# A change to a kernel

A Trainium2 kernel in Tile for eight cores. Each change is traced through the code before it is run; then its result is given, and at the end why.

## The inputs

From the reference program:

~~~python
D_MODEL = 1024
BATCH = 1
SEQ = 2048
DEPTH = 2
CTX_LEN = 256
GRID_W = 64
MIX = D_MODEL
BRANCH_W = MIX // 4
Q_BLOCK = 128
ROPE_THETA = 10000.0
EPS = 1e-6
DA_HEADS = 4
DA_QK = BRANCH_W // (2 * DA_HEADS)
DA_V = BRANCH_W // DA_HEADS
GQ_HEADS = 4
GQ_KV_HEADS = 2
GQ_HD = BRANCH_W // GQ_HEADS
SG_GROUPS = 4
SG_CHUNK = 128
GLA_HEADS = 4
GLA_DV = BRANCH_W // GLA_HEADS
GLA_DK = GLA_DV // 2
GLA_RANK = 16
GLA_NORMALIZER = 16.0
GLA_CHUNK = 32
IN_SIZES = (
    DA_HEADS * 2 * DA_QK, DA_HEADS * 2 * DA_QK, DA_HEADS * DA_V, BRANCH_W,
    GQ_HEADS * GQ_HD, GQ_KV_HEADS * GQ_HD, GQ_KV_HEADS * GQ_HD, BRANCH_W,
    BRANCH_W, BRANCH_W, BRANCH_W,
    GLA_HEADS * GLA_DK, GLA_HEADS * GLA_DK, GLA_HEADS * GLA_DV, BRANCH_W,
    GLA_RANK, GLA_RANK,
)
P_IN = sum(IN_SIZES)
kernel_name = "hybrid_parallel_heads_flow_backbone"
~~~

The reference program's inputs, by name, type and shape, before any split over the cores:

~~~text
x: bfloat16 [1, 2048, 1024]
c: bfloat16 [1, 1024]
ctx: bfloat16 [1, 256, 1024]
c_ctx: bfloat16 [1024]
ada_w: bfloat16 [2, 1024, 3072]
ada_b: bfloat16 [2, 3072]
norm_g: bfloat16 [2, 1024]
w_in: bfloat16 [2, 1024, 3360]
da_lq1: bfloat16 [2, 32]
da_lk1: bfloat16 [2, 32]
da_lq2: bfloat16 [2, 32]
da_lk2: bfloat16 [2, 32]
da_subln_g: bfloat16 [2, 64]
gq_qnorm_g: bfloat16 [2, 64]
gq_knorm_g: bfloat16 [2, 64]
sg_ln_g: bfloat16 [2, 256]
sg_ln_b: bfloat16 [2, 256]
sg_w: bfloat16 [2, 4, 128, 128]
sg_b: bfloat16 [2, 4, 128]
gla_w2_f: bfloat16 [2, 16, 128]
gla_b_f: bfloat16 [2, 128]
gla_w2_b: bfloat16 [2, 16, 128]
gla_b_b: bfloat16 [2, 128]
gla_norm_g: bfloat16 [2, 64]
w_out: bfloat16 [2, 1024, 1024]
final_norm_g: bfloat16 [1024]
~~~

## The kernel

This version passes the check below. Parts that the changes do not touch are left out, as marked.

~~~python
import math
import ml_dtypes
import numpy as np
import concourse.bass as bass
from concourse import mybir
F32 = mybir.dt.float32
F16 = mybir.dt.float16
BF = mybir.dt.bfloat16
ACTF = mybir.ActivationFunctionType
ALU = mybir.AluOpType
AX = mybir.AxisListType
GROUPS = [list(range(8))]
EPS = 1e-6
WAY8 = ("core_a", "core_b", "hbm")
def input_shard_spec():
    return {
        "x": (None, WAY8, None),
        "ctx": (None, WAY8, None),
        "ada_w": (None, None, WAY8),
        "ada_b": (None, WAY8),
    }
def _tables():
    def angles(dim):
        h = dim // 2
        inv = (10000.0 ** (-np.arange(0, h, 2, dtype=np.float32) / np.float32(h))).astype(np.float32)
        tok = np.arange(2048)
        rows = (tok // 64).astype(np.float32)
        cols = (tok % 64).astype(np.float32)
        ang = np.zeros((dim, 2048), np.float32)
        nf = h // 2
        for d in range(dim):
            pos = rows if d < h else cols
            ang[d] = pos * inv[(d % h) % nf]
        return ang
    def rot(dim):
        h = dim // 2
        nf = h // 2
        r = np.zeros((128, 128), np.float32)
        for b in range(128 // dim):
            for half in range(2):
                for i in range(nf):
                    a = b * dim + half * h + i
                    c = a + nf
                    r[c, a] = -1.0
                    r[a, c] = 1.0
        return r
    trig = np.zeros((8, 128, 4, 288), np.float32)
    for k, dim in enumerate((32, 64)):
        ang = np.tile(angles(dim), (128 // dim, 1))
# ... lines 50 to 90 left out
OFF = dict(aq=0, ak=256, av=512, az=768, bq=1024, bk=1280, bv=1408, bz=1536, cu=1792, cv=2048,
           cz=2304, dq=2560, dk=2688, dv=2816, dz=3072, dr=3328)
WGROUPS = dict(k3=((256, 512), (1280, 1408)), v3=((512, 768), (1408, 1536)), cv=((2048, 2304),),
               aq=((0, 256),), bq=((1024, 1280),), dqk=((2560, 2816),), dzr=((3072, 3360),), dv=((2816, 3072),),
               z1=((768, 1024), (1536, 1664)), z2=((1664, 1792), (2304, 2560)), cu=((1792, 2048),))
WTAG = dict(z1="k3", z2="v3", cu="cv")
def kernel(tc, ins, outs):
    nc = tc.nc
    V, S, G, T = nc.vector, nc.scalar, nc.gpsimd, nc.tensor
    out = outs[0]
    trig_np, seg_np, m16_np, gmask_np, bd_np, scan_np = _tables()
    trig_d = nc.inline_tensor(trig_np, name="trigtab")
    seg_d = nc.inline_tensor(seg_np, name="segtab")
    m16_d = nc.inline_tensor(m16_np, name="m16tab")
    gm_d = nc.inline_tensor(gmask_np, name="gmasktab")
    bd_d = nc.inline_tensor(bd_np, name="bdtab")
    scan_d = nc.inline_tensor(scan_np, name="scantab")
    S.preload_act_table_set("natural_log_exp_and_others")
    pid = nc.sync.partition_id()
    from contextlib import ExitStack
    ET = mybir.EngineType
    with ExitStack() as es:
        cp = es.enter_context(tc.sbuf_pool(name="const", bufs=1))
        wk = es.enter_context(tc.sbuf_pool(name="work", bufs=2))
        pb = es.enter_context(tc.psum_pool(name="pb", bufs=3))
        pw = es.enter_context(tc.psum_pool(name="pw", bufs=1))
        pv = es.enter_context(tc.psum_pool(name="pv", bufs=1))
        es.enter_context(tc.manual_schedule(engines={ET.PE, ET.Activation, ET.DVE, ET.Pool, ET.SP}))
        def wt(shape, dt=F32):
            return pw.tile(shape, dt, name="wt", tag="w")
        def ot(shape, dt=F32):
            return pv.tile(shape, dt, name="ot", tag="o")
        def bt():
            return pb.tile([128, 2, 512], F32, name="bt", tag="b")
        m16 = cp.tile([128, 9, 128], F16, name="m16")
        ident = m16[:, 0, :]
        NR = 72
        Kg = cp.tile([128, 8, 6, 288], F16, name="Kg")
        vec = cp.tile([128, 128], BF, name="vec")
        V.memset(vec[:], 0.0)
        xtok = wk.tile([128, 2, 1024], BF, name="xtok", tag="gl", bufs=1)
        ctok = wk.tile([32, 1024], BF, name="ctok", tag="SS", bufs=1)
        adaw = cp.tile([128, 2, 8, 384], BF, name="adaw", tag="Vg")
        nc.sync.dma_start(out=m16[:, 0, :], in_=m16_d[0])
        nc.sync.dma_start(out=vec[0:8, :], in_=ins["c"][0].rearrange("(a b) -> a b", b=128))
        nc.sync.dma_start(out=vec[8:16, :], in_=ins["c_ctx"].rearrange("(a b) -> a b", b=128))
        nc.sync.dma_start(out=vec[40:46, :], in_=ins["ada_b"].rearrange("l (a b) -> (l a) b", b=128))
        nc.sync.dma_start(out=vec[16:32, :], in_=ins["norm_g"].rearrange("l (a b) -> (l a) b", b=128))
        nc.sync.dma_start(out=vec[32:40, :], in_=ins["final_norm_g"].rearrange("(a b) -> a b", b=128))
        nc.sync.dma_start(out=xtok[:], in_=ins["x"][0].rearrange("(t p) d -> p t d", p=128))
        nc.sync.dma_start(out=adaw[:, 0], in_=ins["ada_w"][0].rearrange("(k p) c -> p k c", p=128))
        nc.sync.dma_start(out=ctok[:], in_=ins["ctx"][0])
        nc.sync.dma_start(out=adaw[:, 1], in_=ins["ada_w"][1].rearrange("(k p) c -> p k c", p=128))
        identb = cp.tile([128, 128], BF, name="identb")
        V.tensor_copy(identb[:], ident)
        wtiles = {}
        def load_w(l, names, gate=False):
            src = ins["w_in"][l].rearrange("(k p) c -> p k c", p=128)
            for nm in names:
                parts = WGROUPS[nm]
                n = sum(b - a for a, b in parts)
                t = cp.tile([128, 8, n], BF, name="w_" + nm, tag="w_" + WTAG.get(nm, nm))
                if gate:
                    G.memset(t[0:1, 0, 0:1], 0.0)
                o = 0
                for a, b in parts:
                    nc.sync.dma_start(out=t[:, :, o:o + b - a], in_=src[:, :, a:b])
                    for c in range(a, b, 32):
                        wtiles[(l, c)] = (t, o + c - a)
                    o += b - a
        def wcol(l, c0, n):
            t, o = wtiles[(l, c0)]
            return lambda k: t[:, k, o:o + n]
        trig = cp.tile([128, 4, 288], F32, name="trig")
        segm = cp.tile([128, 2, 8], F32, name="segm")
        gmask = cp.tile([128, 2, 128], F16, name="gmask")
        scanm = cp.tile([128, 592], BF, name="scanm")
        w2 = cp.tile([32, 2, 2, 128], BF, name="w2")
        V.memset(w2[:], 0.0)
        lamv = wk.tile([128, 4, 64], BF, name="lamv", tag="oa", bufs=1)
        lnv = cp.tile([128, 2, 2, 256], BF, name="lnv")
        sgb = cp.tile([1, 2, 4, 128], BF, name="sgb")
        sgbc = cp.tile([1, 4, 32], BF, name="sgbc")
        sgw = wk.tile([128, 2, 4, 128], BF, name="sgw", tag="dall", bufs=1)
        sgwc = cp.tile([32, 4, 128], BF, name="sgwc")
        onesb = cp.tile([128, 128], BF, name="onesb")
        V.memset(onesb[:], 1.0)
        epst = cp.tile([128, 1], F32, name="epst")
        V.memset(epst[:], EPS)
        onesf = cp.tile([128, 16], F32, name="onesf")
        V.memset(onesf[:], 1.0)
        bdb = cp.tile([128, 128], BF, name="bdb")
# ... lines 183 to 185 left out
        def late_loads():
            load_w(0, ("cv",), gate=True)
            for i, nm in enumerate(("sg_ln_g", "sg_ln_b")):
                nc.sync.dma_start(out=lnv[:, :, i, :], in_=ins[nm][:].unsqueeze(0).broadcast_to([128, 2, 256]))
            for i, nm in enumerate(("da_lq1", "da_lk1", "da_lq2", "da_lk2")):
                nc.sync.dma_start(out=lamv[:, i, :],
                                  in_=ins[nm].rearrange("l d -> (l d)").unsqueeze(0).broadcast_to([128, 64]))
            nc.sync.dma_start(out=sgw[:], in_=ins["sg_w"].rearrange("l g i j -> i l g j"))
            nc.sync.dma_start(out=sgb[:], in_=ins["sg_b"][:].unsqueeze(0))
            own = (pid % 4) * 32
            nc.sync.dma_start(out=sgwc[:], in_=ins["sg_w"][0][:, bass.ds(own, 32), :].rearrange("g i j -> i g j"))
            nc.sync.dma_start(out=sgbc[:], in_=ins["sg_b"][0:1, :, bass.ds(own, 32)])
            nc.sync.dma_start(out=gmask[:], in_=gm_d[:])
            nc.sync.dma_start(out=segm[:], in_=seg_d[bass.ds(pid, 1)].rearrange("a p b f -> (a p) b f"))
        kgf = Kg[:].rearrange("p r u f -> p (r u f)").bitcast(F32)
        one2 = float(np.array([1.0, 1.0], np.float16).view(np.float32)[0])
        G.memset(kgf[:, 3456:6912], one2)
        vecT = cp.tile([128, NR], F32, name="vecT")
        def vec_part(r0, r1, d0):
            vps = ot([128, NR], BF)
            T.transpose(vps[:, 0:r1 - r0], vec[r0:r1, :], identb[r0:r1, r0:r1])
            V.tensor_copy(vecT[:, d0:d0 + r1 - r0], vps[:, 0:r1 - r0])
        vec_part(0, 48, 0)
        sce = cp.tile([128, 16], F32, name="sce")
        S.activation(sce[:], vecT[:, 0:16], ACTF.Abs)
        S.activation(sce[:], sce[:], ACTF.Exp, scale=-1.0)
        S.activation(sce[:], sce[:], ACTF.Ln, bias=1.0)
        V.scalar_tensor_tensor(out=sce[:], in0=vecT[:, 0:16], scalar=0.0, in1=sce[:], op0=ALU.min, op1=ALU.subtract)
        S.activation(sce[:], sce[:], ACTF.Exp)
        sc16 = cp.tile([128, 8, 2], F16, name="sc16")
        V.tensor_tensor(out=sc16[:].rearrange("p k v -> p v k"), in0=vecT[:, 0:16].rearrange("p (v k) -> p v k", v=2),
                        in1=sce[:].rearrange("p (v k) -> p v k", v=2), op=ALU.mult)
        xT = cp.tile([128, 8, 288], F32, name="xT")
        sq = wk.tile([128, 8, 288], BF, name="sq", tag="sz", bufs=1)
        def sq_step(c, n):
            S.activation(sq[:, c, 0:n], xT[:, c, 0:n], ACTF.Square)
        def ones_step(ps, c, n):
            T.matmul(ps[:, 0:n], lhsT=onesb[:], rhs=sq[:, c, 0:n], start=(c == 0), stop=(c == 7))
        def rstd_fin(ps, n):
            r = wk.tile([128, 288], F32, name="rstd", tag="grs", bufs=1)
            S.activation(r[:, 0:n], ps[:, 0:n], ACTF.Ln, scale=1.0 / 1024, bias=epst[:])
            S.activation(r[:, 0:n], r[:, 0:n], ACTF.Exp, scale=-0.5)
            return r
        msend = cp.tile([128, 2, 6], F32, name="msend")
        def mod_part(l):
            mps = wt([128, 3, 2])
            for j in range(3):
                for k in range(8):
                    T.matmul(mps[:, j, :], lhsT=adaw[:, l, k, j * 128:(j + 1) * 128], rhs=sc16[:, k, :],
                             start=(k == 0), stop=(k == 7))
            V.tensor_tensor(out=msend[:, l].rearrange("p (a v) -> p a v", v=2), in0=mps[:],
                            in1=vecT[:, 40 + 3 * l:43 + 3 * l].unsqueeze(2).broadcast_to([128, 3, 2]), op=ALU.add)
        mall = cp.tile([128, 2, 8, 6], F32, name="mall")
        modv = cp.tile([128, 2, 24, 2], F32, name="modv")
        amul = cp.tile([128, 2, 8, 2], F32, name="amul")
        def mod_fin(l):
            V.tensor_copy(modv[:, l].rearrange("p (r j) v -> p r (j v)", r=8), mall[:, l])
            for v in range(2):
                V.scalar_tensor_tensor(out=amul[:, l, :, v], in0=modv[:, l, 8:16, v], scalar=1.0,
                                       in1=vecT[:, 16 + 8 * l:24 + 8 * l], op0=ALU.add, op1=ALU.mult)
        def warm(n):
            b = bt()
            for i in range(n):
                T.matmul(b[:, i % 2, :], lhsT=m16[:, 0, :], rhs=Kg[:, 0, 0:2, 0:256], start=True, stop=True)
        mod_block = ExitStack()
        mod_part(0)
        cc = mod_block.enter_context(tc.collective(replica_groups=GROUPS, shared_outs=[mall[:, 0]], sems=1))
        cc.remote_dma_broadcast_einops(mall[:, 0], msend[:, 0], remote_sem=cc.sems[0], repeat="R p f -> S p R f")
        load_w(0, ("k3",), gate=True)
        nc.sync.dma_start(out=m16[:, 1:9, :], in_=m16_d[1:9].rearrange("a p f -> p a f"))
        nc.sync.dma_start(out=trig[:], in_=trig_d[bass.ds(pid, 1)].rearrange("a p b f -> (a p) b f"))
        load_w(0, ("v3",))
        for i, nm in enumerate(("da_subln_g", "gq_qnorm_g", "gq_knorm_g", "gla_norm_g")):
            nc.sync.dma_start(out=vec[64 + 2 * i:66 + 2 * i, :].rearrange("l (h d) -> l h d", h=2),
                              in_=ins[nm][:].unsqueeze(1).broadcast_to([2, 2, 64]))
        nc.sync.dma_start(out=vec[72:74, :], in_=ins["gla_b_f"][:])
        nc.sync.dma_start(out=vec[74:76, :], in_=ins["gla_b_b"][:])
        load_w(0, ("bq", "aq", "dzr", "dqk"))
        nc.sync.dma_start(out=scanm[:], in_=scan_d[:])
        for d, nm in enumerate(("gla_w2_f", "gla_w2_b")):
            nc.sync.dma_start(out=w2[16 * d:16 * d + 16, :, d, :], in_=ins[nm].rearrange("l a b -> a l b"))
        load_w(0, ("dv",))
        V.memset(kgf[:, 0:3456], one2)
        pss = ot([128, 288])
        for c2 in range(4):
            b = bt()
            for i in range(2):
                c = 2 * c2 + i
                bb = b[:, i, 0:144].bitcast(BF)
                for t in range(2):
                    T.transpose(bb[:, t * 128:(t + 1) * 128], xtok[:, t, c * 128:(c + 1) * 128], identb[:])
                T.transpose(bb[:, 256:288], ctok[:, c * 128:(c + 1) * 128], identb[0:32, 0:32])
            V.tensor_copy(xT[:, 2 * c2:2 * c2 + 2, :], b[:, :, 0:144].bitcast(BF))
            for i in range(2):
                sq_step(2 * c2 + i, 288)
        mod_part(1)
        for c in range(8):
            ones_step(pss, c, 288)
        rs = rstd_fin(pss, 288)
        warm(9)
        kps = cp.tile([128, 6, 288], F16, name="kps")
        vsend = cp.tile([128, 2, 6, 65], F16, name="vsend")
        G.memset(vsend[:, :, :, 64:65], 1.0)
        vcs = cp.tile([32, 390], F16, name="vcs")
        vns = cp.tile([32, 256], F16, name="vns")
        G.memset(vcs[:].rearrange("p (u e) -> p u e", e=65)[:, :, 64:65], 1.0)
        Kc = cp.tile([128, 6, 256], F16, name="Kc")
        Vg = cp.tile([128, 8, 2, 390], F16, name="Vg", tag="Vg")
        Vc = cp.tile([128, 2, 390], F16, name="Vc")
        qda = cp.tile([128, 4, 288], F16, name="qda")
        qgq = cp.tile([128, 2, 2, 288], F16, name="qgq")
        mt = [cp.tile([128, 3, 128], F16, name=f"mt{u}") for u in range(4)]
        mt = [mt[0], mt[1], mt[0], mt[1], mt[2], mt[3]]
        vcd = [nc.dram_tensor(f"vcd{l}", [8, 32, 390], F16) for l in range(2)]
        vnd = nc.dram_tensor("vnd", [8, 32, 256], F16)
        sbd = cp.tile([128, 2, 8, 4, 64], F16, name="sbd")
        sinbd = cp.tile([128, 2, 2, 4, 64], F16, name="sinbd")
        qeb = cp.tile([128, 2, 4, 288], BF, name="qeb")
        neglam = cp.tile([128, 2], F32, name="neglam")
        sgwT = cp.tile([128, 2, 4, 128], F16, name="sgwT")
        sgwcT = cp.tile([128, 4, 32], F16, name="sgwcT")
        subg = cp.tile([128, 2], F32, name="subg")
        def late_compute(take, free):
            lamt = wk.tile([128, 2, 2, 32], F32, name="lamt", tag="t1")
# ... lines 310 to 312 left out
            lams = cp.tile([128, 2, 2], F32, name="lams")
            V.tensor_reduce(out=lams[:], in_=lamt[:], axis=AX.X, op=ALU.add)
            yield
            S.activation(lams[:], lams[:], ACTF.Exp)
            yield
            for l in range(2):
                li = 0.8 - 0.6 * math.exp(-0.3 * l)
                V.scalar_tensor_tensor(out=neglam[:, l:l + 1], in0=lams[:, 1, l:l + 1], scalar=-li,
                                       in1=lams[:, 0, l:l + 1], op0=ALU.add, op1=ALU.subtract)
                V.tensor_scalar(out=subg[:, l:l + 1], in0=vecT[:, 48 + l:49 + l], scalar1=1.0 - li, scalar2=None,
                                op0=ALU.mult)
                yield from take()
                ps = wt([128, 4, 128], BF)
                for g in range(4):
                    T.transpose(ps[:, g, :], sgw[:, l, g, :], identb[:])
                yield
                V.tensor_copy(sgwT[:, l], ps[:])
                free()
            yield from take()
            ps = wt([128, 4, 32], BF)
            for g in range(4):
                T.transpose(ps[:, g, :], sgwc[:, g, :], identb[0:32, 0:32])
            yield
            V.tensor_copy(sgwcT[:], ps[:])
            free()
            yield
        cc.wait_inc(cc.sems[0], 16, acquire=[mall[:, 0]])
        mod_block.close()
        mod_fin(0)
        for l in range(2):
            ctxq = l == 0
            NQ = 288 if ctxq else 256
            TT = 3 if ctxq else 2
            def proj(ps_ap, c0, n1):
                wf = wcol(l, c0, 128)
                for k in range(8):
                    T.matmul(ps_ap, lhsT=wf(k), rhs=hT[:, k, 0:n1], start=(k == 0), stop=(k == 7))
            def proj_tok(ps_ap, t, c0, n):
                wf = wcol(l, c0, n)
                t0, tn = (t * 128, 128) if t < 2 else (256, 32)
                for k in range(8):
                    T.matmul(ps_ap, lhsT=hT[:, k, t0:t0 + tn], rhs=wf(k), start=(k == 0), stop=(k == 7))
            hT = wk.tile([128, 8, 288], F16, name="hT", tag="hT", bufs=1)
            cmp_ = wk.tile([128, 8, 32], F32, name="cmp", tag="oa", bufs=1)
# ... lines 357 to 360 left out
            for c in range(8):
                tmp = wk.tile([128, 288], F32, name="htmp", tag="t1")
# ... lines 363 to 365 left out
            def trig_mul(eng, src, k, n):
                xc = wk.tile([128, 2, 288], F16, name="xcs", bufs=2)
                eng.tensor_tensor(out=xc[:, 0, 0:n], in0=src, in1=trig[:, 2 * k, 0:n], op=ALU.mult)
                eng.tensor_tensor(out=xc[:, 1, 0:n], in0=src, in1=trig[:, 2 * k + 1, 0:n], op=ALU.mult)
                return xc
            def perm_mm(b, xc, base, n):
                for i in range(2):
                    for w in range(2):
                        T.matmul(b[:, i, 0:n], lhsT=m16[:, base + 2 * w + i, :], rhs=xc[:, w, 0:n],
                                 start=(w == 0), stop=(w == 1))
            def gq_rms(ps, n):
                gs = wk.tile([128, 288], BF, name="gsq")
                S.activation(gs[:, 0:n], ps[:, 0:n], ACTF.Square)
                return gs
            def gq_scale(ps, gs, n, gcol):
                ss = ot([128, 288])
                T.matmul(ss[:, 0:n], lhsT=bdb[:], rhs=gs[:, 0:n], start=True, stop=True)
                r = wk.tile([128, 288], F32, name="grs", tag="grs", bufs=1)
                S.activation(r[:, 0:n], ss[:, 0:n], ACTF.Ln, scale=1.0 / 64, bias=epst[:])
                S.activation(r[:, 0:n], r[:, 0:n], ACTF.Exp, scale=-0.5)
                xr = wk.tile([128, 288], F32, name="xr", tag="t1")
                V.scalar_tensor_tensor(out=xr[:, 0:n], in0=ps[:, 0:n], scalar=vecT[:, gcol:gcol + 1], in1=r[:, 0:n],
                                       op0=ALU.mult, op1=ALU.mult)
                return xr
# ... lines 390 to 400 left out
            A = bt()
# ... lines 402 to 405 left out
            B = bt()
# ... lines 407 to 424 left out
            vn = wk.tile([128, 3, 256], F16, name="vn", bufs=1)
            def sgu_norm(ps, t):
                tn = 128 if t < 2 else 32
                st = wk.tile([128, 6], F32, name="bnst", bufs=3)
                mv = wk.tile([128, 2], F32, name="bnmv", bufs=3)
# ... lines 430 to 432 left out
                rr = wk.tile([128, 1], F32, name="lnr", bufs=3)
# ... lines 434 to 436 left out
                vt = wk.tile([128, 256], F32, name="lnt", tag="t1")
# ... lines 438 to 443 left out
            END = object()
            def together(gens):
                gens = list(gens)
                while gens:
                    gens = [g for g in gens if next(g, END) is not END]
                    yield
            def vn_loads():
                if ctxq:
                    vnc = box["vnc"] = wk.tile([128, 256], F16, name="vnc", bufs=1)
                    nc.sync.dma_start(out=vnc[:], in_=vnd[bass.ds((pid // 4) * 4, 4)].rearrange("r t f -> (r t) f"))
            wo = []
            def wo_loads():
                for hf in range(4):
                    wtl = cp.tile([128, 2, 1024], BF, name="wo", tag="w_" + ("dqk", "dv", "aq", "bq")[hf])
                    nc.sync.dma_start(out=wtl[:],
                                      in_=ins["w_out"][l].rearrange("(k p) c -> p k c", p=128)[:, 2 * hf:2 * hf + 2, :])
                    wo.append(wtl[:, 0, :])
                    wo.append(wtl[:, 1, :])
                if l == 0:
                    load_w(1, ("k3", "v3", "cv"))
            sz = wk.tile([128, 8, 288], F16, name="sz", tag="sz", bufs=1)
            ytok = wk.tile([128, 3, 8, 64], F16, name="ytok", bufs=1)
            dall = wk.tile([128, 3, 4, 64], F16, name="dall", tag="dall", bufs=1)
            lock = [True]
            def take():
                while lock[0]:
                    yield
                lock[0] = True
            def free():
                lock[0] = False
            def head_rms(src, p, n, dst):
                sq_ = wk.tile([128, 4, 64], F32, name="hsq", bufs=1)
                ss = wk.tile([128, 4], F32, name="hss", bufs=4)
                G.tensor_tensor(out=sq_[0:p, 0:n], in0=src, in1=src, op=ALU.mult)
                yield
                V.tensor_reduce(out=ss[0:p, 0:n], in_=sq_[0:p, 0:n], axis=AX.X, op=ALU.add)
                yield
                S.activation(ss[0:p, 0:n], ss[0:p, 0:n], ACTF.Ln, scale=1.0 / 64, bias=epst[0:p])
                S.activation(ss[0:p, 0:n], ss[0:p, 0:n], ACTF.Exp, scale=-0.5)
                yield
                G.tensor_tensor(out=dst, in0=src, in1=ss[0:p, 0:n].unsqueeze(2).broadcast_to([p, n, 64]), op=ALU.mult)
            def to_yT(src, c, gsc):
                while "yT" not in box:
                    yield
# ... lines 488 to 501 left out
            def fill_gla1():
                qT = wk.tile([128, 288], F32, name="qT", bufs=1)
                kT = wk.tile([128, 288], F32, name="kT", tag="kT", bufs=1)
                r16 = wk.tile([32, 288], F16, name="r16", tag="gsq")
                R = bt()
# ... lines 507 to 510 left out
                A = bt()
# ... lines 512 to 515 left out
                gx = wk.tile([128, 2, 2, 288], F32, name="gx", tag="gx", bufs=1)
                gt_ = gx[:, 0]
                ga = wk.tile([128, 2, 288], F32, name="ga", bufs=1)
                W = bt()
# ... lines 520 to 528 left out
                vtok = wk.tile([128, 3, 256], F16, name="vtok", bufs=1)
                B = bt()
# ... lines 531 to 533 left out
                B = bt()
# ... lines 535 to 538 left out
                P = gx[:, 1].rearrange("p d (c i) -> p d c i", i=32)
# ... lines 540 to 542 left out
                CL = wk.tile([128, 2, 9], F32, name="CL", bufs=1)
# ... lines 544 to 548 left out
                D = wk.tile([128, 18, 32], F32, name="gD", tag="ga", bufs=1)
# ... lines 550 to 552 left out
                kl = wk.tile([128, 2, 288], F16, name="kl", bufs=1)
                kb = kT[:].unsqueeze(1).broadcast_to([128, 2, 288])
                qb = qT[:].unsqueeze(1).broadcast_to([128, 2, 288])
                E = wk.tile([128, 2, 288], F32, name="gE", tag="gE", bufs=2)
                S.activation(E[:], D[:].rearrange("p (d c) i -> p d (c i)", d=2), ACTF.Exp, scale=1.0 / 16)
                DC = wk.tile([128, 2, 9], F32, name="DC", bufs=1)
                S.activation(DC[:], CL[:], ACTF.Exp, scale=1.0 / 16)
                I8 = wk.tile([128, 2, 8], F32, name="I8", bufs=1)
                CL8 = wk.tile([128, 2, 8], F32, name="CL8", bufs=1)
# ... lines 562 to 564 left out
                PF = wk.tile([128, 2, 8], F32, name="PF", bufs=1)
# ... lines 566 to 570 left out
                klt = wk.tile([128, 2, 3, 128], F16, name="klt", bufs=1)
# ... lines 572 to 580 left out
                UA, UB, UC = bt(), wt([128, 512]), ot([128, 512])
                def uslot(n, d):
                    s_ = (d * 3 + (n // 4)) * 64
                    return (UA[:, 0], UA[:, 1], UB, UC)[n % 4][:, s_:s_ + 64]
# ... lines 585 to 591 left out
                gls = wk.tile([128, 2, 2, 65], F32, name="gls", bufs=1)
                SS = wk.tile([128, 2, 8, 64], F32, name="SS", tag="SS", bufs=1)
# ... lines 594 to 614 left out
            def fill_sgv():
                C = bt()
# ... lines 617 to 628 left out
            def fill_state():
# ... lines 630 to 632 left out
                glall = wk.tile([128, 8, 260], F32, name="glall", tag="gl", bufs=1)
                with tc.collective(replica_groups=GROUPS, shared_outs=[glall[:]], sems=1) as cc:
# ... lines 635 to 637 left out
                    qe = wk.tile([128, 2, 288], BF, name="qe", bufs=1)
                    ke = wk.tile([128, 2, 288], BF, name="ke", bufs=1)
                    qe2 = wk.tile([128, 2, 256], F16, name="qe2", bufs=1)
                    Pd = P.rearrange("p d c i -> p d (c i)")
                    C2 = wk.tile([128, 2, 8, 32], F32, name="gC2", tag="ga", bufs=1)
# ... lines 643 to 645 left out
                    E1 = wk.tile([128, 2, 288], F32, name="gE", tag="gE", bufs=2)
                    S.activation(E1[:], Pd, ACTF.Exp, scale=-1.0 / 16)
                    E2 = wk.tile([128, 2, 288], F32, name="gE", tag="gE", bufs=2)
# ... lines 649 to 662 left out
                        G.tensor_copy(sbd[hs, 0, 1:8, h, :], box["SS"][hs, 0, 1:8, :])
                        S.copy(sbd[hs, 1, 0:7, h, :], box["SS"][hs, 1, 0:7, :])
                        yield
                    yield
                    cc.wait_inc(cc.sems[0], 16, acquire=[glall[:]])
                box["coll"] = True
                box.update(qe=qe, ke=ke, qe2=qe2, glall=glall)
                yield from fill_gla()
            def fill_z():
                for c, (a, b) in enumerate(((768, 896), (1536, 1664), (2304, 2432), (3072, 3200))):
                    Z = bt()
                    proj(Z[:, 0, 0:NQ], a, NQ)
                    proj(Z[:, 1, 0:NQ], b, NQ)
                    S.copy(sz[:, 2 * c:2 * c + 2, 0:NQ], Z[:, :, 0:NQ])
                    yield
                yield
                S.activation(sz[:, :, 0:NQ], sz[:, :, 0:NQ], ACTF.Silu)
                S.preload_act_table_set("natural_log_exp_and_others")
                yield
            def fill_late():
# ... lines 683 to 689 left out
                if ctxq:
                    with tc.collective(replica_groups=GROUPS, shared_outs=[vnd[:]], sems=1) as cc:
# ... lines 692 to 694 left out
                        for _ in range(4):
                            yield
                        cc.wait_inc(cc.sems[0], 16, acquire=[vnd[:]])
                    vn_loads()
                else:
# ... lines 700 to 704 left out
            def fill_sgu():
                U = bt()
# ... lines 707 to 712 left out
                yT = box["yT"] = wk.tile([128, 8, 288], F16, name="yT", tag="hT", bufs=1)
# ... lines 714 to 732 left out
            def fill_gla():
                vtok, qe, ke, qe2, glall = (box[n] for n in ("vtok", "qe", "ke", "qe2", "glall"))
                gl5 = glall[:].rearrange("p r (d s v) -> p d s r v", d=2, s=2)
                def combine(d, seg_ctx_only, dst):
                    segs = [0] if seg_ctx_only else ([0, 1] if d == 0 else [1, 0])
                    n = 8 * len(segs)
                    Lm = wk.tile([128, 16], F32, name="cLm", bufs=4)
# ... lines 740 to 744 left out
                    Pp = wk.tile([128, 16], F32, name="cPp", bufs=4)
                    V.tensor_tensor_scan(out=Pp[:, 0:n], data0=onesf[:, 0:n], data1=Lm[:, 0:n], initial=0.0,
                                         op0=ALU.mult, op1=ALU.add)
                    co = wk.tile([128, 16], F32, name="cco", bufs=4)
# ... lines 749 to 756 left out
                    pr = wk.tile([128, 16, 64], F32, name="cpr", tag="SS", bufs=1)
# ... lines 758 to 766 left out
                    si = wk.tile([128, 64], F32, name="csi")
# ... lines 768 to 771 left out
                am = wk.tile([128, 2, 2, 4, 128], F16, name="am", tag="gx", bufs=1)
                amc = wk.tile([32, 2, 4, 32], F16, name="amc", bufs=1)
                combs = [combine(d, e, int(e)) for d in range(2) for e in ((False, True) if ctxq else (False,))]
                def states():
                    while "vn" not in box or "coll" not in box:
                        yield
                    yield
                    for cb in combs:
                        yield from cb
                    box["st"] = True
# ... lines 782 to 797 left out
                gtok = wk.tile([128, 3, 4, 64], F16, name="gtok", tag="kT", bufs=1)
                for t in range(TT):
# ... lines 800 to 826 left out
                    of = wk.tile([128, 4, 64], F32, name="of", bufs=1)
# ... lines 828 to 836 left out
            def fill_q():
# ... lines 838 to 845 left out
                rq = wk.tile([128, 2, 288], F32, name="rq", tag="gE")
                S.activation(rq[:, :, 0:NQ], ssb[:, :, 0:NQ], ACTF.Ln, scale=1.0 / 64, bias=epst[:])
                S.activation(rq[:, :, 0:NQ], rq[:, :, 0:NQ], ACTF.Exp, scale=-0.5)
                A = bt()
# ... lines 850 to 852 left out
                for g in range(2):
                    xr = wk.tile([128, 288], F32, name="xr", tag="t1")
# ... lines 855 to 871 left out
            with tc.collective(replica_groups=GROUPS,
# ... lines 873 to 875 left out
                for i, r0 in enumerate((0, 64)):
                    cc.remote_dma_broadcast_einops(Kg[r0:r0 + 32, :, 0:4, :].rearrange("p r u f -> p r (u f)"),
                                                   kps[r0:r0 + 32, 0:4, :].rearrange("p u f -> p (u f)"),
                                                   remote_sem=cc.sems[1 + i], repeat=bc)
                cc.remote_dma_broadcast_einops(Vg[:].rearrange("p r t f -> p r (t f)"),
                                               vsend[:].rearrange("p t u f -> p (t u f)"), remote_sem=cc.sems[3], repeat=bc)
                cc.remote_dma_broadcast_einops(vcd[l][:], vcs[:], remote_sem=cc.sems[4], repeat="R p f -> S R p f")
                if l == 0:
                    cc.remote_dma_broadcast_einops(mall[:, 1], msend[:, 1], remote_sem=cc.sems[5], repeat=bc)
                load_w(l, ("z1", "z2"), gate=True)
                if l == 0:
                    late_loads()
# ... lines 888 to 890 left out
                while gq in live:
                    live = [g for g in live if next(g, END) is not END]
                cc.wait_inc(cc.sems[0], 16, acquire=[Kg[0:64, :, 4:6, :]])
                for i, r0 in enumerate((0, 64)):
                    cc.wait_inc(cc.sems[1 + i], 16, acquire=[Kg[r0:r0 + 32, :, 0:4, :]])
                cc.wait_inc(cc.sems[3], 16, acquire=[Vg[:]])
                cc.wait_inc(cc.sems[4], 16, acquire=[vcd[l][:]])
                if l == 0:
                    cc.wait_inc(cc.sems[5], 16, acquire=[mall[:, 1]])
            nc.sync.dma_start(out=Vc[:], in_=vcd[l][:].rearrange("(c r) t f -> (r t) c f", c=2))
            G.tensor_copy(Kc[:].rearrange("p u (r f) -> p u r f", r=8), Kg[:, :, :, 256:288].rearrange("p r u f -> p u r f"))
            def qsrc(u, m, a, b):
                if u < 4:
                    return qda[64 * m:64 * m + 64, u, a:b]
                return qgq[:, u - 4, m, a:b]
            def krows(u, m):
                return slice(64 * m, 64 * m + 64) if u < 4 else slice(0, 128)
            def p1(u):
                pm = wk.tile([128, 3, 2, 5], F32, name="pm")
                for t in range(2):
                    for kb_ in range(4):
                        b = bt()
                        for m in range(2):
                            T.matmul(b[:, m, :], lhsT=qsrc(u, m, t * 128, t * 128 + 128),
                                     rhs=Kg[krows(u, m), 2 * kb_:2 * kb_ + 2, u, 0:256], start=True, stop=True)
                        V.tensor_reduce(out=pm[:, t, :, kb_], in_=b[:], axis=AX.X, op=ALU.max)
                        yield
                b = bt()
                for t in range(2):
                    for m in range(2):
                        T.matmul(b[:, m, t * 256:t * 256 + 256], lhsT=qsrc(u, m, t * 128, t * 128 + 128),
                                 rhs=Kc[krows(u, m), u, :], start=True, stop=True, skip_group_check=True)
                V.tensor_reduce(out=pm[:, 0:2, :, 4].rearrange("p t m -> p m t"),
                                in_=b[:].rearrange("p m (t k) -> p m t k", t=2), axis=AX.X, op=ALU.max)
                if ctxq:
                    b = bt()
                    for m in range(2):
                        T.matmul(b[0:32, m, 0:256], lhsT=qsrc(u, m, 256, 288), rhs=Kc[krows(u, m), u, :],
# ... lines 929 to 934 left out
                if ctxq:
                    V.tensor_scalar(out=mt[u][0:32, 2, rows[0]:rows[1] + 1:st], in0=pm[0:32, 2, :, 4], scalar1=-1.0,
                                    scalar2=None, op0=ALU.mult)
                yield
                b = bt()
                ps = b[:, 0, 0:144].bitcast(F16)
                for t in range(2):
# ... lines 942 to 945 left out
                for m in range(2):
                    r = rows[m]
                    d = qda[r:r + 1, u, 0:NQ] if u < 4 else qgq[r:r + 1, u - 4, m, 0:NQ]
                    if m:
                        S.copy(d, ps[r:r + 1, 0:NQ])
                    else:
                        V.tensor_copy(d, ps[r:r + 1, 0:NQ])
                yield
            def scores(u, i):
                b = bt()
                pt = wk.tile([128, 2, 512], F16, name="pt", bufs=3)
                if i < 8:
                    for j in range(2):
                        if u < 4:
                            for m in range(2):
                                T.matmul(b[:, m, j * 256:(j + 1) * 256], lhsT=Kg[krows(u, m), i, u, j * 128:(j + 1) * 128],
                                         rhs=qsrc(u, m, 0, 256), start=True, stop=True, skip_group_check=True)
                        else:
                            T.matmul(b[:, j, :], lhsT=Kg[:, i, u, j * 128:(j + 1) * 128],
                                     rhs=qgq[:, u - 4, :, 0:256], start=True, stop=True)
                    S.activation(pt[:], b[:], ACTF.Exp)
                else:
                    c = i - 8
                    for m in range(2):
                        T.matmul(b[:, m, 0:NQ], lhsT=Kc[krows(u, m), u, 128 * c:128 * c + 128], rhs=qsrc(u, m, 0, NQ),
                                 start=True, stop=True)
                    S.activation(pt[:, :, 0:NQ], b[:, :, 0:NQ], ACTF.Exp)
                return pt
            def values(u, i, pt, o):
                def pvmm(slot, tn, lhsT, rhs):
                    T.matmul(o[0:tn, slot, :], lhsT=lhsT, rhs=rhs, start=(i == 0 and slot == 0 and lhsT is first[0]),
                             stop=(i == 9), skip_group_check=True)
                first = [None]
                if i < 8:
                    for j in range(2):
                        for t in range(2):
                            for m in range(2):
                                if u < 4:
                                    w = pt[:, m, j * 256 + t * 128:j * 256 + t * 128 + 128]
                                else:
                                    w = pt[:, j, m * 256 + t * 128:m * 256 + t * 128 + 128]
                                if first[0] is None:
                                    first[0] = w
                                pvmm(t * 2 + m, 128, w, Vg[:, i, j, u * 65:u * 65 + 65])
                else:
# ... lines 991 to 995 left out
            def normalise(u, o):
                rl = wk.tile([128, 6], F32, name="rl")
                for (p, s0, s1) in ((128, 0, 4), (32, 4, 6))[0:TT - 1]:
# ... lines 999 to 1006 left out
                    else:
                        rv = rl[0:p, s0:s1].rearrange("p (t m) -> p t m", m=2)
                        V.tensor_scalar(out=rv[:, :, 1], in0=rv[:, :, 1], scalar1=neglam[0:p, l:l + 1], scalar2=None,
                                        op0=ALU.mult)
                        a_ = wk.tile([128, 6, 64], F32, name="oa", tag="oa", bufs=1)
                        V.tensor_tensor(out=a_[0:p, s0:s1], in0=o[0:p, s0:s1, 0:64], in1=rb, op=ALU.mult)
                        av = a_[0:p, s0:s1].rearrange("p (t m) e -> p t m e", m=2)
                        G.tensor_tensor(out=dall[0:p, t0:t1, u, :], in0=av[:, :, 0, :], in1=av[:, :, 1, :], op=ALU.add)
                threads.append(post(u))
            def post(u):
                for _ in range(3):
                    yield
                if u >= 4:
                    yield from to_yT(lambda p, t: ytok[0:p, t, 2 * (u - 2):2 * (u - 2) + 2, :].rearrange("p h v -> p (h v)"),
                                     u - 2, None)
                elif u % 2:
                    gens = []
                    for t in range(TT):
                        p = 128 if t < 2 else 32
                        gens.append(head_rms(dall[0:p, t, u - 1:u + 1], p, 2, ytok[0:p, t, u - 1:u + 1]))
                    yield from together(gens)
                    yield
                    yield
                    yield from to_yT(lambda p, t: ytok[0:p, t, u - 1:u + 1, :].rearrange("p h v -> p (h v)"), u // 2,
                                     subg[:, l:l + 1])
            threads = []
            def tick(n=2):
                k = 0
                for g in list(threads):
                    if k == n:
                        break
                    if next(g, END) is END:
                        threads.remove(g)
                    k += 1
            order = (4, 5, 0, 1, 2, 3)
            done1 = []
            def p1_all():
                for u in order:
                    yield from p1(u)
                    done1.append(u)
            g1 = p1_all()
            threads += [gg] if gg in live else []
            threads += [fill_z(), fill_late()]
            stream = [(u, i) for u in order for i in range(10)]
            pend, nrm, o = [], None, None
            pos, slot = 0, 0
            while pos < len(stream) or pend or nrm:
                if pos < len(stream):
                    u, i = stream[pos]
                    if i or (u in done1 and "free" in box):
                        pend.append((u, i, scores(u, i)))
                        pos += 1
                    else:
                        pend.append(None)
                else:
                    pend.append(None)
                if nrm:
                    normalise(*nrm)
                    nrm = None
                next(g1, None)
                if pos == 0:
                    next(g1, None)
                if len(pend) > 2:
                    e = pend.pop(0)
                    if e:
                        u, i, pt = e
                        if i == 0:
                            o = ot([128, 6, 65])
                        values(u, i, pt, o)
                        if i == 9:
                            nrm = (u, o)
                if pos == len(stream) and not any(pend):
                    pend = []
                tick(3 if slot > 3 else 1)
                slot += 1
            while threads:
                tick(4)
            yT = box["yT"]
            sq = wk.tile([128, 8, 288], BF, name="sq", tag="sz", bufs=1)
            pss = ot([128, 288])
            for n2 in range(4):
                b = bt()
                for i in range(2):
                    n = 2 * n2 + i
                    for j, c in enumerate((4, 5, 6, 7, 2, 3, 0, 1)):
                        T.matmul(b[:, i, 0:NQ], lhsT=wo[c][:, n * 128:(n + 1) * 128], rhs=yT[:, c, 0:NQ],
                                 start=(j == 0), stop=(j == 7))
                    for v, (a, e) in enumerate(((0, 256), (256, 288))[0:2 if ctxq else 1]):
                        V.scalar_tensor_tensor(out=xT[:, n, a:e], in0=b[:, i, a:e], scalar=modv[:, l, 16 + n, v:v + 1],
                                               in1=xT[:, n, a:e], op0=ALU.mult, op1=ALU.add)
                    sq_step(n, NQ)
                if n2 > 1:
                    ones_step(pss, 2 * n2 - 4, NQ)
                    ones_step(pss, 2 * n2 - 3, NQ)
            for n in range(4, 8):
                ones_step(pss, n, NQ)
            if l == 0:
                warm(8)
            rs = rstd_fin(pss, NQ)
            if l == 0:
                load_w(1, ("bq", "aq", "dqk", "dzr", "dv"))
        xf = wk.tile([128, 8, 256], BF, name="xf", tag="sz", bufs=1)
        for c in range(8):
            V.scalar_tensor_tensor(out=xf[:, c, :], in0=xT[:, c, 0:256], scalar=vecT[:, 32 + c:33 + c], in1=rs[:, 0:256],
                                   op0=ALU.mult, op1=ALU.mult)
        osend = wk.tile([128, 2, 1024], BF, name="osend", tag="gl", bufs=1)
        for t in range(2):
            b = bt()
            ps = b[:, 0, :].bitcast(BF)
            for c in range(8):
                T.transpose(ps[:, c * 128:(c + 1) * 128], xf[:, c, t * 128:(t + 1) * 128], identb[:])
            S.copy(osend[:, t, :], ps[:])
        tags = ("dqk", "dv", "aq", "bq", "cv", "k3", "v3", "dzr")
        ogs = [cp.tile([128, 8, 256], BF, name=f"og{i}", tag="w_" + tags[i]) for i in range(8)]
        outv = out[0].rearrange("(r t p) d -> p r t d", r=8, t=2)
        with tc.collective(replica_groups=GROUPS, shared_outs=[og[:] for og in ogs], sems=8) as cc:
            for i in range(8):
                cc.remote_dma_broadcast_einops(ogs[i][:], osend[:, i // 4, 256 * (i % 4):256 * (i % 4) + 256],
                                               remote_sem=cc.sems[i], repeat="R p f -> S p R f")
            for i in range(8):
                cc.wait_inc(cc.sems[i], 16, acquire=[ogs[i][:]])
        for i in range(8):
            nc.sync.dma_start(out=outv[:, :, i // 4, 256 * (i % 4):256 * (i % 4) + 256], in_=ogs[i][:])
~~~

## The check

Each version is built for the chip and then run in the instruction-level simulator with its race detector on. The run must end, and the outputs must be finite and agree with the reference within bounds. A version can fail by a data race, a semaphore race, a deadlock, NaN or inf, wrong values, a read of memory that it has not written, or a refusal by the build. The simulator fills memory that was never written with NaN and refuses most reads of bytes that still belong to an earlier tile. Tile gives a tile its slot at its first write; tiles of one tag take their slots in the order in which the code first writes them, while other ready work may be reordered; a deadlock over slots is found when the kernel is built.

## Change 1, to the kernel above

~~~diff
--- before.py
+++ after.py
@@ -3,6 +3,7 @@
 import numpy as np
 import concourse.bass as bass
 from concourse import mybir
+from concourse.replica_groups import CoreAddress, get_dma_mask_from_physical, logical_to_physical_core_id
 F32 = mybir.dt.float32
 F16 = mybir.dt.float16
 BF = mybir.dt.bfloat16
@@ -125,7 +126,7 @@
         m16 = cp.tile([128, 9, 128], F16, name="m16")
         ident = m16[:, 0, :]
         NR = 72
-        Kg = cp.tile([128, 8, 6, 288], F16, name="Kg")
+        Kg = cp.tile([128, 8, 6, 288], F16, name="Kg", tag="Kg")
         vec = cp.tile([128, 128], BF, name="vec")
         V.memset(vec[:], 0.0)
         xtok = wk.tile([128, 2, 1024], BF, name="xtok", tag="gl", bufs=1)
@@ -1082,6 +1083,8 @@
             while threads:
                 tick(4)
             yT = box["yT"]
+            if l == 1:
+                break
             sq = wk.tile([128, 8, 288], BF, name="sq", tag="sz", bufs=1)
             pss = ot([128, 288])
             for n2 in range(4):
@@ -1100,30 +1103,70 @@
                     ones_step(pss, 2 * n2 - 3, NQ)
             for n in range(4, 8):
                 ones_step(pss, n, NQ)
-            if l == 0:
-                warm(8)
+            warm(8)
             rs = rstd_fin(pss, NQ)
-            if l == 0:
-                load_w(1, ("bq", "aq", "dqk", "dzr", "dv"))
-        xf = wk.tile([128, 8, 256], BF, name="xf", tag="sz", bufs=1)
-        for c in range(8):
-            V.scalar_tensor_tensor(out=xf[:, c, :], in0=xT[:, c, 0:256], scalar=vecT[:, 32 + c:33 + c], in1=rs[:, 0:256],
-                                   op0=ALU.mult, op1=ALU.mult)
+            load_w(1, ("bq", "aq", "dqk", "dzr", "dv"))
+        ogK = cp.tile([128, 6, 2, 1024], BF, name="ogK", tag="Kg")
+        ogx = [cp.tile([128, 2, 1024], BF, name=f"og{nm}", tag="w_" + nm) for nm in ("cv", "dzr")]
+        ogs = [ogK[:, i] for i in range(6)] + [t[:] for t in ogx]
         osend = wk.tile([128, 2, 1024], BF, name="osend", tag="gl", bufs=1)
-        for t in range(2):
-            b = bt()
-            ps = b[:, 0, :].bitcast(BF)
-            for c in range(8):
-                T.transpose(ps[:, c * 128:(c + 1) * 128], xf[:, c, t * 128:(t + 1) * 128], identb[:])
-            S.copy(osend[:, t, :], ps[:])
-        tags = ("dqk", "dv", "aq", "bq", "cv", "k3", "v3", "dzr")
-        ogs = [cp.tile([128, 8, 256], BF, name=f"og{i}", tag="w_" + tags[i]) for i in range(8)]
+        with tc.collective(replica_groups=GROUPS, shared_outs=[ogK[:], ogx[0][:], ogx[1][:]], sems=8) as cc:
+            sq = wk.tile([128, 8, 288], BF, name="sq", tag="sz", bufs=1)
+            xg = wk.tile([128, 8, 256], BF, name="xg", tag="SS", bufs=1)
+            pst = ot([128, 2])
+            bo = bt()
+            bo = bo[:].rearrange("p t f -> p (t f)").bitcast(BF).rearrange("p (t f) -> p t f", t=2)
+            def tail_step(n):
+                for t in range(2):
+                    T.matmul(pst[:, t:t + 1], lhsT=sq[:, n, t * 128:t * 128 + 128], rhs=onesb[:, 0:1],
+                             start=(n == 0 and t == 0), stop=(n == 7), skip_group_check=True)
+                    T.transpose(bo[:, t, n * 128:(n + 1) * 128], xg[:, n, t * 128:t * 128 + 128], identb[:])
+            for n2 in range(4):
+                b = bt()
+                for i in range(2):
+                    n = 2 * n2 + i
+                    for j, c in enumerate((4, 5, 6, 7, 2, 3, 0, 1)):
+                        T.matmul(b[:, i, 0:256], lhsT=wo[c][:, n * 128:(n + 1) * 128], rhs=yT[:, c, 0:256],
+                                 start=(j == 0), stop=(j == 7))
+                    V.scalar_tensor_tensor(out=xT[:, n, 0:256], in0=b[:, i, 0:256], scalar=modv[:, 1, 16 + n, 0:1],
+                                           in1=xT[:, n, 0:256], op0=ALU.mult, op1=ALU.add)
+                    sq_step(n, 256)
+                    V.tensor_scalar(out=xg[:, n, :], in0=xT[:, n, 0:256], scalar1=vecT[:, 32 + n:33 + n], scalar2=None,
+                                    op0=ALU.mult)
+                    if n > 1:
+                        tail_step(n - 2)
+            tail_step(6)
+            tail_step(7)
+            r2 = wk.tile([128, 2], F32, name="r2", bufs=1)
+            S.activation(r2[:], pst[:], ACTF.Ln, scale=1.0 / 1024, bias=epst[:])
+            S.activation(r2[:], r2[:], ACTF.Exp, scale=-0.5)
+            S.activation(osend[:, 0, :], bo[:, 0, :], ACTF.Copy, scale=r2[:, 0:1])
+            V.tensor_scalar(out=osend[:, 1, :], in0=bo[:, 1, :], scalar1=r2[:, 1:2], scalar2=None, op0=ALU.mult)
+            for arm in tc.SwitchCoreId([ET.Pool]):
+                rank = arm.logical % 8
+                first = logical_to_physical_core_id(arm.logical - rank, arm.node_id_4)
+                if rank:
+                    mask = get_dma_mask_from_physical(arm.pa.phys, first)
+                    to = CoreAddress.from_physical(first)
+                    for t in range(2):
+                        i = 4 * t + rank // 2
+                        cc.remote_dma(ogs[i][:, rank % 2, :], osend[:, t, :], remote_sem=cc.sems[i], pid=to.pnc,
+                                      routing_id=to.rid, dma_engine_mask=mask)
+                else:
+                    cc.wait_entry_barrier(synchronizes=[ogK[:], ogx[0][:], ogx[1][:]])
+                    for t in range(2):
+                        for j in range(4):
+                            inc = 0
+                            for r in (2 * j, 2 * j + 1):
+                                if r:
+                                    src = logical_to_physical_core_id(arm.logical + r, arm.node_id_4)
+                                    inc += bin(get_dma_mask_from_physical(src, first)).count("1")
+                            cc.wait_inc(cc.sems[4 * t + j], inc, acquire=[ogs[4 * t + j]])
         outv = out[0].rearrange("(r t p) d -> p r t d", r=8, t=2)
-        with tc.collective(replica_groups=GROUPS, shared_outs=[og[:] for og in ogs], sems=8) as cc:
-            for i in range(8):
-                cc.remote_dma_broadcast_einops(ogs[i][:], osend[:, i // 4, 256 * (i % 4):256 * (i % 4) + 256],
-                                               remote_sem=cc.sems[i], repeat="R p f -> S p R f")
-            for i in range(8):
-                cc.wait_inc(cc.sems[i], 16, acquire=[ogs[i][:]])
         for i in range(8):
-            nc.sync.dma_start(out=outv[:, :, i // 4, 256 * (i % 4):256 * (i % 4) + 256], in_=ogs[i][:])
+            j = i % 4
+            if j:
+                nc.sync.dma_start(out=outv[:, 2 * j:2 * j + 2, i // 4, :], in_=ogs[i])
+            else:
+                nc.sync.dma_start(out=outv[:, 0, i // 4, :], in_=osend[:, i // 4, :])
+                nc.sync.dma_start(out=outv[:, 1, i // 4, :], in_=ogs[i][:, 1, :])
~~~

### Trace

1. Hunks in order.
- Import of `CoreAddress`, `get_dma_mask_from_physical`, `logical_to_physical_core_id`.
- `Kg` gets the explicit tag "Kg", pool `cp`, one slot.
- `if l == 1: break` leaves the layer loop after `yT = box["yT"]`.
- The remaining tail of the loop body runs for l = 0 only, with `warm(8)` and `load_w(1, ...)` unconditional.
- `xf`, its transposes and the eight `og` tiles in w_ tags go. `ogK` (tag "Kg") and `ogx` (tags "w_cv", "w_dzr") come; `ogs` are views of [128,2,1024].
- The collective opens before the last projection. New `xg` (tag "SS"), `pst` (PSUM tag "o"), `bo` (PSUM tag "b"), `tail_step`, `r2`; `osend` is scaled straight out of PSUM.
- The broadcast becomes a `remote_dma` from ranks 1 to 7 to rank 0 in Pool arms, with computed wait counts.
- The output DMAs use `ogs`, with `osend` for row block 0.

2. The break. Layer 1 previously ran projection, `pss` and `rstd_fin` in the loop. Does the moved code still have its names? `yT` is assigned before the break; `wo` is rebuilt per layer by `wo = []`; `sq_step` reads the kernel's local `sq`, rebound inside the collective before its first call. `modv[:, 1, 16 + n, 0:1]` is the same slice that l = 1, v = 0 used. The call that fills `wo` for l = 1 is in left-out lines and is unchanged.

3. Slot sizes. `Kg`: 8*6*288*2 = 27648 bytes per partition; `ogK`: 6*2*1024*2 = 24576. "w_cv": 8*256*2 = 4096 against 2*1024*2 = 4096. "w_dzr": 8*288*2 = 4608. "SS": 2*8*64*4 = 4096 against `xg` 8*256*2 = 4096. "gl": 8*260*4 = 8320 against 4096. Only `r2`, 8 bytes before padding, is new.

4. Could opening the collective early clash with `wo`? `wo` sits in w_dqk, w_dv, w_aq and w_bq; the new outputs sit in Kg, w_cv and w_dzr. The last users of those slots are layer 1's attention and projections, issued before `while threads` ends. No instruction inside the new block reads `Kg`, so handing over that slot does not depend on the block's own work.

5. PSUM slots of "b", three of them. First writes on PE: b for n2 = 0 (n = 0, 1), then b for n2 = 1 at n = 2, then `bo` by `tail_step(0)` at the end of n = 2. So b0, b1 and bo hold the slots. n2 = 2 needs b0's slot: its readers are the two `scalar_tensor_tensor` of n = 0 and 1, which depend on nothing later. n2 = 3 takes b1's slot after n = 2 and 3 are read. `bo` stays for the rest, and no fifth tile is asked for. Does PE stall in a circle? `tail_step(n - 2)` needs `sq[:, n-2]` and `xg[:, n-2]`, both from an earlier n. No cycle.

6. PSUM bits. `pst` has two one-column groups in one bank. At n = 0, t = 0 `start` is true; the Trainium skill's PSUM page says that this clears the bits of the whole bank over the quadrants written. At n = 0, t = 1 `start` is false, so column 1's bit is clear and the matmul overwrites. From n = 1 to 7 both columns add. No other `start` falls in that bank. Transposes go to `bo`: 1024 F32 viewed as 2048 BF, split into t = 0 and 1, 2 KiB each, one bank per t. Every run is 128 bf16 starting on a multiple of 256 bytes; a transpose overwrites and needs no bits. The output dtype BF matches the input.

7. Arithmetic. lhsT = `sq[:, n, t*128:+128]`, rhs = `onesb[:, 0:1]`: out is [128 tokens, 1], the sum over 128 features; eight n give 1024. `r2` = exp(-0.5*ln(sum/1024 + eps)). `xg` is xT times the final norm gain per feature; the transpose puts tokens on partitions, so `r2[:, t:t+1]` is the right per-partition factor. Rounding to bf16 before rather than after the factor changes relative error little.

8. Operands. `xg` uses a [128,1] F32 scalar in SBUF. `S.activation(osend[:, 0, :], bo[:, 0, :], ACTF.Copy, scale=r2[:, 0:1])` reads PSUM on ScalarE with a pointer scale, which the Trainium skill's ScalarE page describes as an allowed form. VectorE reads only `bo[:, 1, :]`, the other bank, with one PSUM input. The two engines may run together without sharing a bank.

9. Routing. Rank 1: i = 0 and 4, half 1. Rank 4: i = 2 and 6, half 0. Rank 7: i = 3 and 7, half 1. Readers: j = i % 4 covers rows 2j and 2j+1, and i // 4 = t, so `outv[:, 2*j:2*j+2, t, :]` is [128,2,1024] in rank order. For j = 0, row 0 comes from rank 0's `osend` and row 1 from `ogs[i][:, 1, :]`, so the half that no rank sends is not read.

10. Semaphores. Eight semaphores, one per i. For j = 0 only rank 1 posts; for j = 1 ranks 2 and 3 post. The wait is for the sum of the mask bits of those senders, from the same function and arguments as the sender's mask. Two senders share one semaphore, which the Trainium skill's DMA page warns about for intermediate counts. Here the wait asks for the full total, and no third increment exists, so the count cannot be met early. Sends wait on `osend` through tile dependencies. Rank 0 takes the entry barrier with the three outputs named.

11. Ranks 1 to 7: what do their output DMAs read? The loop over `range(8)` is outside the arms, so every core reads `ogs`. On ranks 1 to 7 no sender targets them and no `wait_inc` runs. Their `ogK` bytes were last filled as `Kg`, and the two `ogx` tiles as weights. Is that a read of another tile's bytes? `shared_outs=[ogK[:], ogx[0][:], ogx[1][:]]` takes those slots for the new tiles on every core when the collective opens, so ownership has moved although the content is old. The bytes were all written earlier, so no NaN fill comes through from them. The copies that those cores produce are wrong, so the result hangs on the output being taken from rank 0. The printed lines do not show which core's `out` is compared; this remains the open risk.

12. Weighing. PSUM slots, bits, routing and counts close. The riskiest new access is the `ogs` read on ranks 1 to 7, closed only by the `shared_outs` handover in step 11. If it did not close, a stale read (G) would come first and wrong values from those cores (F) second. The consistent addressing of rank 0 as the only receiver favours a pass by a modest margin.

Verdict before the run: it passes the check (chance of passing: 57 in 100).

### Result

The version read memory that it had not written, or went out of bounds.

~~~text
concourse.bass_interp.WorkerFailure: Worker process crashed during simulation: 2 (exit code 1), 3 (exit code 1), 4 (exit code 1), 5 (exit code 1), 6 (exit code 1)
Worker 2 raised RuntimeError: Attempt to read data for sbuf tensor ogK_4516 (id: 447) accessed memory that's potentially conflicting with
- Kg_115 (line 129, id: 7)
(The other workers' errors are in this exception's `raised`, and on stderr.)
~~~

## Trying a fix

Step 11 found the read: the loop over `range(8)` is outside the arms. Worker 2 reads `ogK` (id 447), to which no sender writes there, so its bytes still conflict with `Kg` (id 7, line 129); `shared_outs` did not close it. `ogx` reads share the slip. Only rank 0 may run the output copies.

~~~diff
--- before.py
+++ after.py
@@ -1164,9 +1164,11 @@
                             cc.wait_inc(cc.sems[4 * t + j], inc, acquire=[ogs[4 * t + j]])
         outv = out[0].rearrange("(r t p) d -> p r t d", r=8, t=2)
-        for i in range(8):
-            j = i % 4
-            if j:
-                nc.sync.dma_start(out=outv[:, 2 * j:2 * j + 2, i // 4, :], in_=ogs[i])
-            else:
-                nc.sync.dma_start(out=outv[:, 0, i // 4, :], in_=osend[:, i // 4, :])
-                nc.sync.dma_start(out=outv[:, 1, i // 4, :], in_=ogs[i][:, 1, :])
+        for arm in tc.SwitchCoreId([ET.SP]):
+            if arm.logical % 8 == 0:
+                for i in range(8):
+                    j = i % 4
+                    if j:
+                        nc.sync.dma_start(out=outv[:, 2 * j:2 * j + 2, i // 4, :], in_=ogs[i])
+                    else:
+                        nc.sync.dma_start(out=outv[:, 0, i // 4, :], in_=osend[:, i // 4, :])
+                        nc.sync.dma_start(out=outv[:, 1, i // 4, :], in_=ogs[i][:, 1, :])
~~~

Ranks 1 to 7 no longer read any gathered tile, and rank 0 reads only halves that its peers send or its own `osend`. The reads follow the Pool join, so they wait for the largest announced counts, which are rank 0's. New risks are the switch on SP holding DMAs, which no printed line has tried, and a check that would want `out` from every core. Rank 0 as sole receiver speaks against the second. Chance of passing: 72 in 100.

The patched version passed the check.

The run confirms that confining the output copies to rank 0's SP arm cures the refused reads; it passed in the simulator, not on a chip. It also shows that the check does not need these copies from ranks 1 to 7, and that DMAs in an SP arm build. The patch writes no wait of its own and gives up only copies that were wrong anyway. No run tested the `ogx` reads apart from those of `ogK`.

## Why change 1 failed

The rule is the stated check's: most reads of bytes that still belong to an earlier tile are refused, and these are among them. Naming a tile in `shared_outs` does not make the bytes the new tile's; a write does. Before the change every core received every output tile by `remote_dma_broadcast_einops`, and its reads of each tile waited for the announced 16, so an unguarded loop over `range(8)` was sound everywhere.

On a chip the read would not fault; ranks 1 to 7 would copy old `Kg` and weight bytes into their `out`. Whether that does harm depends on whether those cores' `out` is used or shared, which the printed lines do not settle; the patched version, which writes nothing there, passed.

The trace in hindsight. Step 11 went wrong. It found the exact read, then closed it with "`shared_outs=[...]` takes those slots for the new tiles on every core", "so ownership has moved although the content is old". That was assumed. Asking who writes `ogK` on rank 3 gives no line: the sends target `first`. Step 12 even named G as the outcome if this closure failed, then forecast a pass.

The open risk that step 11 kept, which core's `out` is compared, did no harm: the patched version writes `out` on rank 0 alone and passes.

Step 4 holds: the slots of w_dzr, w_cv and Kg are separate from those of `wo`, and the patched version keeps that reuse of slots. Step 5 says that `tail_step(0)` comes at the end of n = 2, which is right. Its clause "no fifth tile is asked for" is a miscount: the four `b` and `bo` are five tiles of tag "b". Its own order of slots already serves all five, so nothing failed by it. Step 7 speaks of rounding to bf16 before rather than after the factor; `xg` and `osend` are both BF, so the values are rounded before and after it. The patched version keeps this and passes.

To carry over. When a broadcast to all cores becomes a send to one, check for every core what writes the receive tile before each read left outside the rank arms; naming it in `shared_outs` fills nothing.
